# A change to a kernel

A Trainium2 kernel in raw Bass. Each change is traced through the code before it is run; then its result is given, and at the end why.

## The inputs

From the reference program:

~~~python
D_MODEL = 1024
BATCH = 1
SEQ = 256
DEPTH = 1
ATT_HEADS = 16
ATT_KV_HEADS = 2
ATT_HEAD_DIM = 64
WINDOW = 128
ROPE_DIM = ATT_HEAD_DIM // 4
ROPE_THETA = 500000.0
ML_HEADS = 8
ML_QK_DIM = 64
ML_V_DIM = 128
ML_CHUNK = 64
GATE_CAP = 15.0
PEER_HEADS = 8
PEER_KEY_DIM = 128
N_KEYS = 128
N_EXPERTS = N_KEYS * N_KEYS
PEER_TOPK = 16
PEER_TOKEN_BLOCK = 128
EPS = 1e-6
ATT_Q_W = ATT_HEADS * ATT_HEAD_DIM
ATT_KV_W = ATT_KV_HEADS * ATT_HEAD_DIM
ML_QK_W = ML_HEADS * ML_QK_DIM
ML_V_W = ML_HEADS * ML_V_DIM
IN_SPLITS = (ATT_Q_W, ATT_KV_W, ATT_KV_W, ML_QK_W, ML_QK_W, ML_V_W, ML_HEADS, ML_HEADS, ML_V_W, D_MODEL, D_MODEL)
IN_WIDTH = ATT_Q_W + 2 * ATT_KV_W + 2 * ML_QK_W + 2 * ML_V_W + 2 * ML_HEADS + 2 * D_MODEL
SB_HEADS = 8
SB_HEAD_DIM = 64
SB_WIDTH = SB_HEADS * SB_HEAD_DIM
Q_BLOCK = 128
HG_HEADS = 4
HG_KEY_DIM = 128
HG_VAL_DIM = 128
HG_KEY_WIDTH = HG_HEADS * HG_KEY_DIM
HG_WIDTH = HG_HEADS * HG_VAL_DIM
HG_CHUNK = 64
MIX_WIDTH = SB_WIDTH + HG_WIDTH
def setup_inputs(seed=0):
    out = dict(first_inputs(seed))
    for name, value in second_inputs(seed + 1).items():
        if name != "x":
            out[name + "_2"] = value
    return out
def setup_inputs(seed=0):
    import zlib
    import numpy as np
    out = dict(_drawn_inputs(seed))
    spreads = {}
    factors = {'ml_i_bias': 8.0,
     'q_norm_gain': 6.15,
     'k_norm_gain': 6.124,
     'attn_sinks': 28.399,
     'ml_out_norm_gain': 3.222,
     'norm1_g_2': 4.511,
     'q_norm_g_2': 25.824,
     'k_norm_g_2': 27.954,
     'lb_table_2': 3.214,
     'hg_norm_g_2': 8.0,
     'norm2_g_2': 13.508}
    for name, (base, spread) in spreads.items():
        noise = np.random.default_rng([zlib.crc32(name.encode()), seed]).standard_normal(out[name].shape)
        drawn = base * np.exp(spread * noise) if base else spread * noise
        out[name] = __import__('jax').numpy.asarray(drawn.astype(out[name].dtype))
    for name, factor in factors.items():
        out[name] = (out[name] * factor).astype(out[name].dtype)
    return out
~~~

## The kernel

This version passes the check below. Parts that the changes do not touch are left out, as marked.

~~~python
from contextlib import ExitStack
import numpy as np
import concourse.bass as bass
from concourse import mybir
F32 = mybir.dt.float32
R32 = mybir.dt.float32r
U32 = mybir.dt.uint32
I32 = mybir.dt.int32
ALU = mybir.AluOpType
ACT = mybir.ActivationFunctionType
AX = mybir.AxisListType.X
P = 128
S = 256
NB = S // P
D = 1024
KT = D // P
EPS = 1e-6
NEG = -1e30
AH, AKV, AD = 16, 2, 64
# ... lines 20 to 22 left out
MH, MQ, MV = 8, 64, 128
CAP = 15.0
PH, NKEY, TOPK = 8, 128, 16
# ... lines 26 to 40 left out
HH, HK, HV = 4, 128, 128
LEVELS = (1, 2, 4, 8, 16, 32, 64, 128)
ATT_GROUPS = ((0, 0, 8), (0, 8, 8), (1, 0, 4), (1, 4, 4), (1, 8, 4), (1, 12, 4))
NATT = len(ATT_GROUPS)
ABANK = (3, 0, 1, 2)
SBW = SH * SD
HGW = HH * HV
FF = -(-8 * D // (3 * 256)) * 256
W2N = 3 * SBW + 2 * HH * HK + 2 * HGW + 2 * D
CW = 512
LB = 3
PICKS = NB * PH * TOPK
ARENA_ROWS = 7
XN_ROW = 12
LOG_EXP = "natural_log_exp_and_others"
# ... lines 56 to 64 stand in the diff
PI_IN = 3.1415925
def inv_freq():
    return (np.float32(ROPE_THETA) ** (-np.arange(0, ROPE, 2, dtype=np.float32) / np.float32(ROPE))).astype(np.float32)
def build(nc, a, out):
    ctx = ExitStack()
    with ctx:
        def sb(name, shape, dt=F32):
            return ctx.enter_context(nc.sbuf_tensor(name, shape, dt))
        made = {}
        def sem(name):
            if name not in made:
                made[name] = ctx.enter_context(nc.semaphore(name))
            return made[name]
# ... lines 78 to 83 left out
        xres = sb("xres", [P, NB, D])
        with ExitStack() as shared:
            xn = shared.enter_context(nc.sbuf_tensor("xn", [P, NB, D], F32))
        hT_lo = sb("hT_lo", [P, KT, S], R32)
        hT_hi = sb("hT_hi", [P, KT, S], R32)
# ... lines 89 to 91 left out
        ps = ctx.enter_context(nc.psum_tensor("ps", [P, 8, 512], F32))
# ... lines 93 to 107 left out
        ident = sb("ident", [P, P])
# ... lines 109 to 114 left out
        gcol = sb("gcol", [P, 4, KT])
# ... lines 116 to 125 left out
        rr = sb("rr", [P, NB])
# ... lines 127 to 162 left out
        def probs_of(k):
            b, _, n = ATT_GROUPS[k]
# ... lines 165 to 184 left out
        x3n = h2
# ... lines 186 to 194 left out
        wgt = sb("wgt", [P, 2, TOPK])
        diag = sb("diag", [P, 4, P])
        gsum = sb("gsum", [P, 2, PR])
        def at(first, *shape, dt=F32):
            return Area(first).take(*shape, dt=dt)
        qk2 = at(0, NB, 2 * SBW)
# ... lines 201 to 204 left out
        hv = at(11264, NB, HGW)
        hq = at(12288, HH, S)
        hf = at(13312, HH, S)
        hg = at(14336, HH, S)
        key = at(15360, HH, S)
        xlev = at(17408, 2, HH * S)
        AT = at(19456, NB, HH, P)
        ATx = at(20480, HH, P)
        xlev2 = at(20992, 2, HH * S)
        xl = [xlev[:, 0, :], xlev[:, 1, :], xlev2[:, 0, :], xlev2[:, 1, :]]
# ... lines 215 to 220 stand in the diff
        ohgT_hi = at(5120, HGW // P, S, dt=R32)
        ohgT_lo = at(6144, HGW // P, S, dt=R32)
        osq = at(15360, NB, HH, P)
        orr = at(13312, NB, HH, P)
        rbc = at(17408, S)
        sqj = at(18432, NB, 4, S)
        sqx = Area().take(NB, 4, S)
        mixT2_hi = at(10240, KT, S, dt=R32)
        mixT2_lo = at(12288, KT, S, dt=R32)
# ... lines 230 to 239 left out
        lbt = sb("lbt", [P, 2, HH])
        lbs = sb("lbs", [P, 5, HH])
# ... lines 242 to 253 left out
        def pick_row(k, first, n):
            if k in ARENA_PICKS:
                return rows_a[:, ARENA_PICKS.index(k), first:first + n]
            if k == XN_ROW:
                return xn[:].rearrange("p a b -> p (a b)")[:, first:first + n]
            return rows_w[:, RING_ROWS.index(k), first:first + n]
# ... lines 260 to 265 left out
        chunks = []
# ... lines 267 to 287 left out
        NPEER = len(chunks)
# ... lines 289 to 314 left out
        FLAT = ("down", "branch_sb", "branch_hg")
# ... lines 316 to 332 left out
        def split_units(n, g):
            cols = HALF if chunks[n][0] in FLAT else chunks[n][1][g].shape[2] + (2 * MH if n == 0 else 0)
# ... lines 335 to 339 left out
        def upper_parts(act, n, g, first=0):
            for u, t, cols in split_units(n, g)[first:]:
                if n in (0, NPEER) and g == 0 and t.start == 0:
                    act.wait_ge(sem(f"unit_loaded{n}"), 16)
                else:
                    act.wait_ge(slot_sem(n, g), loads[n, g])
                if n == 0 and t.start == 0:
                    act.wait_ge(sem("gate_cols"), 16)
                if u >= 4:
                    act.wait_ge(sem("unit_used"), u - 3)
                act.activation(hi_of(n, u)[:, t, 0:cols], raw_half(n, g)[:, t, 0:cols], ACT.Copy).then_inc(sem("hi_ready"), 1)
                if n == NPEER and g == 0 and first == 0:
                    break
        def lower_parts(pool, n, g):
            for u, t, cols in split_units(n, g):
                pool.wait_ge(sem("hi_ready"), u + 1)
                pool.tensor_tensor(lo_of(n, u)[:, t, 0:cols], raw_half(n, g)[:, t, 0:cols], hi_of(n, u)[:, t, 0:cols].bitcast(F32),
                                   ALU.subtract).then_inc(sem("lo_ready"), 1)
# ... lines 358 to 370 left out
        for k in range(NATT + 3):
            after1[ATT0 + k].append(("attend", k))
        for j in range(MH // 2 + 1):
            after1[MEM0 + j].append(("memory", j))
        after1[N1H + 1].append(("turn_hm", 0))
        BATCHES = SH // 2
        NLEV = len(LEVELS)
# ... lines 378 to 383 stand in the diff
            after2[REST0 + k].append(("rest", k))
        for k in range(NLEV + 1):
            after2[LEV0 + k].append(("level", k))
        for k in range(BATCHES):
            after2[REST0 + 2 + k].append(("osb", k))
        after2[LEV0 + NLEV + 2].append(("read", 0))
        after2[LEV0 + NLEV + 3].append(("squares", 0))
        halves2 = halves_of(NPEER, N2)
        @block.sync
        def _(sp):
            for b in range(NB):
                sp.dma_start(xres[:, b, :], a["x"][b * P:(b + 1) * P, :]).then_inc(sem(f"x_loaded{b}"), 16)
            for n, (nm, views) in enumerate(chunks):
# ... lines 397 to 401 left out
                if n == NO1:
                    sp.wait_ge(sem("in_turned"), TURNED_HM + 4)
# ... lines 404 to 407 left out
                for g, v in enumerate(views):
# ... lines 409 to 412 left out
                    if nm == "down":
                        to = raw_half(n, g).rearrange("p (r t) c -> p r (t c)", r=2)
                    elif nm in FLAT:
                        to = raw_half(n, g).rearrange("p t c -> p (t c)").rearrange("p (t c) -> p t c", c=CW)
                    else:
                        to = raw_half(n, g)[:, :, 0:v.shape[2]]
                    if n in (0, NPEER) and g == 0:
                        sp.dma_start(to[:, 0:KU, :], v[:, 0:KU, :]).then_inc(sem(f"unit_loaded{n}"), 16)
                        to, v = to[:, KU:KT, :], v[:, KU:KT, :]
                        if n == NPEER:
                            sp.wait_ge(sem(f"row{TOPK - 1}"), 16 * NB * PH)
                    sp.dma_start(to, v).then_inc(slot_sem(n, g), 16)
# ... lines 425 to 428 left out
            for b in range(NB):
                for e in range(2):
                    es = slice(e * CW, (e + 1) * CW)
                    sp.wait_ge(sem("x5_ready"), 2 * b + e + 1)
                    sp.dma_start(out[b * P:(b + 1) * P, es], xres[:, b, es]).then_inc(sem("stored"), 16)
            sp.wait_ge(sem("stored"), NB * 2 * 16)
        @block.gpsimd
        def _(pool):
            step = [0]
            def link(ins):
                step[0] += 1
                ins.then_inc(sem("pool_step"), 1)
                pool.wait_ge(sem("pool_step"), step[0])
# ... lines 442 to 498 left out
            for g in range(NB * PH):
# ... lines 500 to 503 left out
                for k in range(TOPK):
# ... lines 505 to 508 left out
                    elif k == 8:
                        lower_parts(pool, *halves1[-1])
                        pool.wait_ge(sem("r_ready"), R_X2 + 2)
                    elif k == 9:
                        pool.wait_ge(sem("unit_used"), unit[NPEER - 1, 1] + 2)
# ... lines 514 to 516 left out
            for n, g in halves_of(NPEER, NFFN) + ffn_halves:
                lower_parts(pool, n, g)
        @block.tensor
        def _(pe):
            n_half = [0]
            def begin_half(evac, first, apart=0):
                h = n_half[0]
                if h - first >= LB + apart:
                    pe.wait_ge(sem(evac), h - first - LB + 1 - apart)
                elif h - first >= LB:
# ... lines 527 to 533 stand in the diff
                        pe.wait_ge(sem("mixed"), mixed + ts.stop // 2)
                    hi, lo = hi_of(n, u), lo_of(n, u)
                    for t in range(ts.start, ts.stop):
                        if fresh is not None:
                            pe.wait_ge(sem("in_low"), fresh + max(t + 1, 2))
                        for j in range(2):
# ... lines 540 to 546 stand in the diff
                            for e, (still, moving) in enumerate(parts):
                                ins = pe.matmul(to, still, moving, start=(t == 0 and (j == 0 or n == 0) and e == 0), stop=(t == KT - 1 and e == 2),
                                                skip_group_check=True)
                    ins.then_inc(sem("unit_used"), 1)
            pe.wait_ge(sem("ident_ready"), 1)
            for b in range(NB):
                for t in range(KT):
                    if t % (KT // 2) == 0:
                        pe.wait_ge(sem("xn_ready"), 2 * b + t // (KT // 2) + 1)
                    ins = pe.transpose(ps[:, 4 + t // 2, (t % 2) * S + b * P:(t % 2) * S + (b + 1) * P], xn1[:, b, t * P:(t + 1) * P], ident[:])
                    if b and t % 2:
                        ins.then_inc(sem("in_turned"), 1)
# ... lines 559 to 623 left out
            def memory(j):
                if j >= 1:
                    w = MV + 1
                    for g in (2 * j - 2, 2 * j - 1):
# ... lines 628 to 630 left out
                        bank = ps[:, 6 + g % 2, :]
# ... lines 632 to 636 left out
                if j < MH // 2:
# ... lines 638 to 642 left out
                    for i in range(2):
                        r = slice(i * MQ, (i + 1) * MQ)
                        bank = ps[:, 4 + i, :]
# ... lines 646 to 648 left out
            def turn_hm(_):
                for t in range(KT):
# ... lines 651 to 653 left out
                    if t % 2:
                        ins.then_inc(sem("in_turned"), 1)
            def turn_x2(i):
# ... lines 657 to 660 left out
                ins.then_inc(sem("in_turned"), 1)
            do = {"turn_qk": turn_qk, "attend": attend, "gate_rows": gate_rows, "spread": spread, "memory": memory, "turn_hm": turn_hm}
# ... lines 663 to 692 left out
            def first_query(n, g):
                for j in range(2):
                    to = ps[:, ABANK[3 * j], 0:S]
                    js = slice(j * P, (j + 1) * P)
                    for u, ts, cols in split_units(n, g):
                        if j == 0:
                            pe.wait_ge(sem("lo_ready"), u + 1)
                        hi, lo = hi_of(n, u), lo_of(n, u)
                        for t in range(ts.start, ts.stop):
                            if j == 0:
                                pe.wait_ge(sem("in_low"), LOW_X2 + max(t + 1, 2))
# ... lines 704 to 710 left out
                        if j and ts.start == 0:
                            pe.wait_ge(sem("sk_loaded"), 32)
                            pe.wait_ge(sem("q_evac"), 1)
                            for p in range(2):
                                half = slice(p * (P // 2), (p + 1) * (P // 2))
                                ins = pe.matmul(ps[:, 6 + p, 0:NKEY], qpT[half, 0, 0:P], sk[half, 0, :], start=True, stop=True)
                            ins.then_inc(sem("key_scores"), 1)
            for r, (n, g) in enumerate(halves_of(NQUERY, NPEER)):
                if r:
                    split_half(n, g, False, ps[:, ABANK[r], :])
                else:
                    first_query(n, g)
# ... lines 723 to 734 stand in the diff
                pe.wait_ge(sem("scr_ready"), NB * NR + 1)
                acc = ps[:, 6 - 2 * b:8 - 2 * b, :]
                for c in range(2):
                    ins = pe.matmul(acc[:, c, :], ident[:], xres[:, b, c * CW:(c + 1) * CW], start=True, stop=True)
                for p in range(b * PICKS // NB, min((b + 1) * PICKS // NB, PICKS - 1)):
                    pe.wait_ge(sem("diag_ready"), p + 1)
                    for c in range(2):
                        ins = pe.matmul(acc[:, c, :], diag[:, p % 4, :], pick_row(p % TOPK, D + c * CW, CW),
# ... lines 743 to 750 stand in the diff
                for j in range(8):
                    for b in range(NB):
                        ins = pe.transpose(ps[:, 4 + j // 2, (j % 2) * S + b * P:(j % 2) * S + (b + 1) * P],
                                           qk2[:, b, j * P:(j + 1) * P], ident[:])
                ins.then_inc(sem("sb_turned"), 1)
            def z_scores(k):
# ... lines 757 to 766 left out
            def rest(k):
# ... lines 768 to 776 left out
            def osb(k):
# ... lines 778 to 786 left out
            def level(k):
                if k == 0:
                    pe.wait_ge(sem("key_ready"), 1)
                    pe.wait_ge(sem("p2_evac"), 8)
# ... lines 791 to 807 left out
            def read(_):
                pe.wait_ge(sem("level_taken"), NLEV + 1)
                pe.wait_ge(sem("p2_evac"), 12)
                pe.wait_ge(sem("logw_ready"), BATCHES)
                for b in range(NB):
                    for h in range(HH):
                        o = ps[:, 4 + b, h * P:(h + 1) * P]
                        hs_ = slice(h * P, (h + 1) * P)
                        ins = pe.matmul(o, hv[:, b, hs_], AT[:, b, h, :], start=(h == 0), stop=(b == 0), skip_group_check=True)
                        if b:
                            ins = pe.matmul(o, hv[:, 0, hs_], ATx[:, h, :], start=False, stop=True, skip_group_check=True)
                ins.then_inc(sem("o_done"), 1)
            def squares(_):
                pe.wait_ge(sem("osq_ready"), NB)
                for b in range(NB):
# ... lines 823 to 831 stand in the diff
            pe.wait_ge(sem("osb_split"), BATCHES)
            for v, (x_hi, x_lo) in enumerate(((osbT_hi, osbT_lo), (ohgT_hi, ohgT_lo))):
                if v:
                    pe.wait_ge(sem("ohg_ready"), 1)
                for g in range(2):
                    for u, _, _ in split_units(N2 + v, g):
                        pe.wait_ge(sem("lo_ready"), u + 1)
                        hi, lo = [w[:, u // 2 % 2].rearrange("p a c -> p (a c)").rearrange("p (t c) -> p t c", c=CW) for w in (w_hi, w_lo)]
                        for j in range(4):
                            to = ps[:, 4 * v + 2 * g + j // 2, (j % 2) * S:(j % 2 + 1) * S]
                            js = slice(j * P, (j + 1) * P)
# ... lines 843 to 848 left out
            def turn_sum(i):
# ... lines 850 to 853 left out
                ins.then_inc(sem("in_turned"), 1)
# ... lines 855 to 859 left out
            def last_down(c):
# ... lines 861 to 865 left out
                hi, lo = [v[:, w].rearrange("p (r t) c -> p r (t c)", r=2) for v in (w_hi, w_lo)]
# ... lines 867 to 874 left out
            def down(c):
                n, g = down_half[c]
                pe.wait_ge(sem("hid_ready"), c + 1)
                for u, _, _ in split_units(n, g):
                    j = u % 2
                    pe.wait_ge(sem("lo_ready"), u + 1)
                    hi, lo = [w[:, u // 2 % 2].rearrange("p (r t) c -> p r (t c)", r=2)[:, j, :] for w in (w_hi, w_lo)]
# ... lines 882 to 889 left out
            for c, n in enumerate(ffn_chunk):
                if c >= 2:
                    pe.wait_ge(sem("hid_ready"), c - 1)
                for g in range(2):
                    split_half(n, g, False, ps[:, (2 * c + g) % 4, :], fresh=None if c or g else LOW_X4)
                    if c == 0 and g == 0:
                        pe.wait_ge(sem("r4_ready"), 1)
                        pe.wait_ge(sem("in_low"), LOW_X4 + 2)
# ... lines 898 to 904 left out
        def _(act):
            step = [0]
            def link(ins):
                step[0] += 1
                ins.then_inc(sem("act_step"), 1)
                act.wait_ge(sem("act_step"), step[0])
            for t, v in (("pos", pos_i[:]), ("freq", freq[:])):
                act.dma_start(v, a[t]).then_inc(sem("pos_loaded"), 16)
            act.dma_start(gcol[:], a["gcol"]).then_inc(sem("gain_loaded"), 16)
            act.dma_start(raw_half(0, 0)[:, :, HALF:HALF + 2 * MH], w1[:, :, MI0:MO0]).then_inc(sem("gate_cols"), 16)
            act.preload_act_table_set(LOG_EXP)
            act.wait_ge(sem("ident_ready"), 1)
            for b in range(NB):
# ... lines 918 to 920 left out
                act.activation(rr[:, b:b + 1], ms[:, b:b + 1], ACT.Exp, scale=-0.5).then_inc(sem("r_ready"), 1)
            upper_parts(act, 0, 0)
            act.wait_ge(sem("gain_loaded"), 16)
            for t in range(KT):
                act.wait_ge(sem("in_turned"), t // 2 + 1)
                act.activation(hT_hi[:, t, :], ps[:, 4 + t // 2, (t % 2) * S:(t % 2 + 1) * S], ACT.Copy, scale=gcol[:, 0, t:t + 1]).then_inc(sem("in_hi"), 1)
# ... lines 927 to 930 left out
            def leave1(n, g):
# ... lines 932 to 935 left out
                bank = ps[:, (h + 2) % LB, :]
                col = c * CW + g * HALF
                by_block = bank.rearrange("p (b c) -> p b c", b=NB)
                if nm == "kv":
                    act.activation(p1[:, :, AV0:MQ0], ps[:, 2:4, AKV * AD:HALF], ACT.Copy)
                    act.activation(p1[:, :, MQ0:MQ0 + 2 * MH], ps[:, 2:4, HALF:HALF + 2 * MH], ACT.Copy).then_inc(sem("gates_left"), 1)
# ... lines 942 to 944 left out
                if nm == "aq":
                    act.activation(sq, bank, ACT.Square).then_inc(sem("qk_squared"), 1)
# ... lines 947 to 959 left out
            def sines(_):
# ... lines 961 to 963 left out
                act.activation(gt[:, 2:4, :, :], gt[:, 0:2, :, :], ACT.Tanh, scale=1.0 / CAP).then_inc(sem("gates_tanh"), 1)
# ... lines 965 to 970 left out
            def turn_qk(b):
                act.wait_ge(sem("qk_turned"), b + 1)
                for j in range(2):
                    act.activation(qT[:, 4 * j:4 * j + 4, b * P:(b + 1) * P], ps[:, 4 + j, :].rearrange("p (a b) -> p a b", a=4), ACT.Copy,
                                   scale=qkcol[:, 0:1])
                act.activation(kT[:, :, b * P:(b + 1) * P], ps[:, 6, 0:S].rearrange("p (a b) -> p a b", a=2), ACT.Copy,
                               scale=qkcol[:, 1:2]).then_inc(sem("qkT_ready"), 1)
# ... lines 978 to 1015 left out
            def memory(j):
                for h in (2 * j - 2, 2 * j - 1):
                    act.wait_ge(sem("num_done"), h + 1)
                    bank = ps[:, 6 + h % 2, 0:2 * (MV + 1)].rearrange("p (a b) -> p a b", a=2)
# ... lines 1020 to 1024 left out
            def hm_root(_):
# ... lines 1026 to 1028 left out
                act.activation(den[:, 2, :, :], den[:, 2, :, :], ACT.Exp, scale=-0.5).then_inc(sem("hm_root"), 1)
# ... lines 1030 to 1056 left out
            for t in range(KT):
                act.wait_ge(sem("in_turned"), TURNED_HM + t // 2 + 1)
                act.activation(hmT_hi[:, t, :], ps[:, 4 + t // 2, (t % 2) * S:(t % 2 + 1) * S], ACT.Copy,
                               scale=mlgain[:, t:t + 1]).then_inc(sem("in_hi"), 1)
            upper_parts(act, *halves1[N1H + 3])
            def upper_mix1(k):
                act.wait_ge(sem("mixed_sum"), k + 1)
                act.activation(mixT_hi[:, 2 * k:2 * k + 2, :], ps[:, 4 + k, :].rearrange("p (a b) -> p a b", a=2), ACT.Copy).then_inc(sem("mixed_hi"), 1)
            def upper_x2(i):
                act.wait_ge(sem("in_turned"), TURNED_X2 + i + 1)
                for t in (2 * i, 2 * i + 1):
                    act.activation(hT_hi[:, t, :], ps[:, 4 + i, (t % 2) * S:(t % 2 + 1) * S], ACT.Copy, scale=gcol[:, 1, t:t + 1]).then_inc(sem("in_hi"), 1)
            def squares_x2(i):
                act.wait_ge(sem("x2_ready"), i + 1)
                for b in range(NB):
                    act.activation(sqx[:, b, i, :], xres[:, b, i * HALF:(i + 1) * HALF], ACT.Square, accum_out=ssq[:, b, i:i + 1]).then_inc(sem("x_sq"), 1)
            def leave_query(q, h, n):
                act.activation(qpT[:, h:h + n, :], ps[:, ABANK[q], 0:n * S].rearrange("p (a b) -> p a b", a=n), ACT.Copy).then_inc(sem("q_evac"), 1)
# ... lines 1075 to 1097 left out
            act.activation(scr[0][:, 0, :, :], ps[:, 6:8, 0:NKEY], ACT.Copy).then_inc(sem("scr_ready"), 1)
            squares_x2(2)
            squares_x2(3)
            def leave_scores(r):
# ... lines 1102 to 1104 left out
                act.activation(scr[r // NR][:, h + first:h + PR, :, :].rearrange("p h q k -> p q h k"),
                               ps[:, 4 + 2 * (r % 2):6 + 2 * (r % 2), first * NKEY:PR * NKEY].rearrange("p q (h k) -> p q h k", k=NKEY),
                               ACT.Copy).then_inc(sem("scr_ready"), 1)
            for r, (n, g) in enumerate(halves_of(NQUERY, NPEER)):
# ... lines 1109 to 1116 left out
                if r == 0:
# ... lines 1118 to 1122 left out
                    act.activation(rr[:], ms[:], ACT.Exp, scale=-0.5).then_inc(sem("r_ready"), 1)
            for r in range(NR, NB * NR):
                leave_scores(r)
            act.wait_ge(sem("r_ready"), R_X2 + 1)
            def gate_exp(r):
                act.wait_ge(sem("best_shifted"), r + 1)
                x = gates[:, r * PR * TOPK:(r + 1) * PR * TOPK]
                act.activation(x, x, ACT.Exp, scale=rr[:, r // NR:r // NR + 1]).then_inc(sem("best_exp"), 1)
            def weights_of(g, k, n):
# ... lines 1132 to 1140 left out
                for i in range(k, k + n):
# ... lines 1142 to 1144 left out
                    act.activation(diag[:, p % 4, :], ident[:], ACT.Copy, scale=wgt[:, o, i:i + 1]).then_inc(sem("diag_ready"), 1)
            def leave_first(_):
                act.wait_ge(sem("row_free"), PICKS // NB)
                act.activation(xres[:, 0, :], ps[:, 6:8, :].rearrange("p a b -> p (a b)"), ACT.Copy).then_inc(sem("x3_left"), 1)
                act.wait_ge(sem("x3_left"), 1)
                act.activation(h2[:, 0, :], xres[:, 0, :], ACT.Square, accum_out=ssq[:, 0, 0:1]).then_inc(sem("x3_sq"), 1)
                act.wait_ge(sem("x3_sq"), 1)
# ... lines 1152 to 1160 stand in the diff
                if g % PR == 0:
                    act.wait_ge(sem("gates_ready"), g // PR + 1)
                k = 0
                for n in gelu_steps(g):
                    weights_of(g, k, n)
                    k += n
                    if g == PH and k == n:
                        leave_first(0)
                    if g == PH + 4 and k == n:
                        for t in range(KT):
                            upper_x3(0, t)
                if g % PR == 0 and g // PR + 1 < NB * NR:
# ... lines 1173 to 1186 stand in the diff
                h = 2 * c + g
                act.wait_ge(sem("unit_used"), unit[n, g] + 2)
                bank = ps[:, h % LB, :]
                bank2 = bank.rearrange("p (a b) -> p a b", a=2)
# ... lines 1191 to 1197 stand in the diff
                    ins = act.activation(hv[:, :, cols], by_block, ACT.Copy)
                elif nm == "g2":
                    t = 2 * (h - 14)
                    ins = act.activation(sg2[t // KT][:, t % KT:t % KT + 2, :], bank2, ACT.Copy)
                else:
                    dst = {"hq": hq, "hf": hf, "hg": hg}[nm]
                    ins = act.activation(dst[:, 2 * g:2 * g + 2, :], bank2, {"hq": ACT.Silu, "hf": ACT.Sigmoid, "hg": ACT.Copy}[nm])
                ins.then_inc(sem("p2_evac"), 1)
            def turn_sb(_):
                act.wait_ge(sem("sb_turned"), 1)
                for j in range(4):
                    ins = act.activation(qkT2[:, 2 * j:2 * j + 2, :], ps[:, 4 + j, :].rearrange("p (a b) -> p a b", a=2), ACT.Copy,
                                         scale=sbgain[:, j // 2:j // 2 + 1])
# ... lines 1211 to 1221 left out
            def soft(k):
# ... lines 1223 to 1225 left out
                act.activation(e, e, ACT.Exp, scale=-1.0).then_inc(sem("soft_exp"), 1)
# ... lines 1227 to 1239 left out
            def osb(k):
                act.wait_ge(sem("osb_done"), k + 1)
                act.activation(osbT_hi[:, k, :], ps[:, 3, 0:S], ACT.Copy).then_inc(sem("osb_hi"), 1)
            def squares(_):
                act.wait_ge(sem("o_done"), 1)
                for b in range(NB):
                    act.activation(osq[:, b, :, :], ps[:, 4 + b, :].rearrange("p (a b) -> p a b", a=HH), ACT.Square).then_inc(sem("osq_ready"), 1)
            def hg_gate(_):
                act.wait_ge(sem("p2_evac"), 14)
                act.activation(hg, hg, ACT.Silu).then_inc(sem("hg_ready"), 1)
            def o_scale(_):
                act.wait_ge(sem("osq_summed"), 1)
                act.preload_act_table_set(LOG_EXP)
                for b in range(NB):
                    ins = act.activation(orr[:, b, :, :], ps[:, 6 + b, :].rearrange("p (a b) -> p a b", a=HH), ACT.Ln, scale=1.0 / HV, bias=eps_col[:, 0:1])
                link(ins)
                act.activation(orr, orr, ACT.Exp, scale=-0.5).then_inc(sem("o_scaled"), 1)
            def gates2(_):
                act.wait_ge(sem("p2_evac"), len(halves2))
                for v in range(2):
                    act.activation(sg2[v], sg2[v], ACT.Sigmoid).then_inc(sem("g2_ready"), 1)
            def lb_exp(_):
# ... lines 1262 to 1267 stand in the diff
            act2[7].append((log_f, 0))
            for k in range(BATCHES):
                act2[8 + k].append((soft, k))
                act2[REST0 + 1 + k].append((weights, k))
                act2[REST0 + 2 + k].append((osb, k))
            for k in range(NLEV):
                act2[8 + k].append((decay, k))
            act2[12].append((soft_ln, 0))
            act2[18].append((hg_gate, 0))
            act2[19].append((squares, 0))
# ... lines 1278 to 1285 left out
            def upper_mix(k):
                act.wait_ge(sem("mixed_sum"), 4 + k + 1)
                act.activation(mixT2_hi[:, 2 * k:2 * k + 2, :], ps[:, 4 + k, :].rearrange("p (a b) -> p a b", a=2), ACT.Copy).then_inc(sem("mixed_hi"), 1)
            def upper_x4(i):
                act.wait_ge(sem("in_turned"), TURNED_X4 + i + 1)
                for t in (2 * i, 2 * i + 1):
                    act.activation(hT_hi[:, t, :], ps[:, 4 + i, (t % 2) * S:(t % 2 + 1) * S], ACT.Copy, scale=gcol[:, 3, t:t + 1]).then_inc(sem("in_hi"), 1)
            def squares_x4(i):
                act.wait_ge(sem("x4_ready"), i + 1)
                for b in range(NB):
                    act.activation(sqj[:, b, i, :], xres[:, b, i * HALF:(i + 1) * HALF], ACT.Square, accum_out=ssq[:, b, i:i + 1]).then_inc(sem("x_sq"), 1)
# ... lines 1297 to 1319 left out
            act.activation(rr[:], ms[:], ACT.Exp, scale=-0.5).then_inc(sem("r_ready"), 1)
            act.wait_ge(sem("rbc_done"), 1)
            act.activation(rbc, ps[:, 4, 0:S], ACT.Copy).then_inc(sem("rbc_ready"), 1)
            def hidden_hi(c):
# ... lines 1324 to 1326 left out
                act.activation(hid_hi[:, c % 4, :, :], ps[:, (2 * c + 1) % 4, :].rearrange("p (a b) -> p a b", a=2), ACT.Copy).then_inc(sem("hid_hi"), 1)
# ... lines 1328 to 1338 left out
        def _(dve):
            step = [0]
            def link(ins):
                step[0] += 1
                ins.then_inc(sem("dve_step"), 1)
                dve.wait_ge(sem("dve_step"), step[0])
# ... lines 1345 to 1358 left out
            for b in range(NB):
                dve.wait_ge(sem("r_ready"), b + 1)
# ... lines 1361 to 1363 left out
            for t in range(KT):
                dve.wait_ge(sem("in_hi"), t // 2 * 2 + 2)
                dve.scalar_tensor_tensor(out=hT_lo[:, t, :], in0=ps[:, 4 + t // 2, (t % 2) * S:(t % 2 + 1) * S], scalar=gcol[:, 0, t:t + 1],
                                         in1=hT_hi[:, t, :].bitcast(F32), op0=ALU.mult, op1=ALU.subtract).then_inc(sem("in_low"), 1)
# ... lines 1368 to 1380 left out
            def qk_squares(i):
                n = NB * (4 if i else AKV)
                dve.wait_ge(sem("qk_squared"), i + 1)
                dve.tensor_reduce(hst[:, 0, 0:n], sq[:, 0:n * AD].rearrange("p (h d) -> p h d", d=AD), AX, ALU.add).then_inc(sem("qk_ms"), 1)
            def qk_rotate(i):
                n = 4 if i else AKV
                bank = ps[:, (i + 2) % LB, :].rearrange("p (b c) -> p b c", b=NB) if i else ps[:, 2:4, 0:AKV * AD]
                first = (i - 1) * HALF if i else AK0
                to = p1[:, :, first:first + n * AD].rearrange("p b (h d) -> p b h d", d=AD)
# ... lines 1390 to 1428 left out
            for j in range(4):
                bank = ps[:, 4 + j, :].rearrange("p (h b c) -> p h b c", h=2, b=2)
# ... lines 1431 to 1496 left out
            def gate_att(k):
                bank = ps[:, ABANK[k], :].rearrange("p (a b) -> p a b", a=2)
# ... lines 1499 to 1502 left out
            for t in range(KT):
                dve.wait_ge(sem("in_hi"), HI_HM + t // 2 * 2 + 2)
                dve.scalar_tensor_tensor(out=hmT_lo[:, t, :], in0=ps[:, 4 + t // 2, (t % 2) * S:(t % 2 + 1) * S], scalar=mlgain[:, t:t + 1],
                                         in1=hmT_hi[:, t, :].bitcast(F32), op0=ALU.mult, op1=ALU.subtract).then_inc(sem("in_low"), 1)
            for k in range(4):
                gate_att(k)
            def mix_low(k):
                dve.wait_ge(sem("mixed_hi"), k + 1)
                t = slice(2 * k, 2 * k + 2)
                dve.tensor_tensor(mixT_lo[:, t, :], ps[:, 4 + k, :].rearrange("p (a b) -> p a b", a=2),
                                  mixT_hi[:, t, :].bitcast(F32), ALU.subtract).then_inc(sem("mixed"), 1)
            for k, (n, g) in enumerate(halves_of(NML, NO1)):
                t = slice(2 * k, 2 * k + 2)
                bank = ps[:, 4 + k, :].rearrange("p (a b) -> p a b", a=2)
                dve.wait_ge(sem("unit_used"), unit[n, g] + 2)
                link(dve.tensor_tensor(sgm[:, t, :], bank, sgm[:, t, :], ALU.mult))
                dve.tensor_tensor(bank, ps[:, ABANK[k], :].rearrange("p (a b) -> p a b", a=2), sgm[:, t, :], ALU.add).then_inc(sem("mixed_sum"), 1)
# ... lines 1520 to 1522 left out
            def add_half(i, n, g, ready, bank):
                dve.wait_ge(sem("unit_used"), unit[n, g] + 2)
                x = xres[:, :, i * HALF:(i + 1) * HALF]
                dve.tensor_tensor(x, x, ps[:, bank, :].rearrange("p (b c) -> p b c", b=NB), ALU.add).then_inc(sem(ready), 1)
            def lower_x2(i):
                for t in (2 * i, 2 * i + 1):
                    dve.wait_ge(sem("in_hi"), HI_X2 + 2 * i + 2)
                    dve.scalar_tensor_tensor(out=hT_lo[:, t, :], in0=ps[:, 4 + i, (t % 2) * S:(t % 2 + 1) * S], scalar=gcol[:, 1, t:t + 1],
                                             in1=hT_hi[:, t, :].bitcast(F32), op0=ALU.mult, op1=ALU.subtract).then_inc(sem("in_low"), 1)
# ... lines 1532 to 1605 left out
                    route_best(r, 1)
                else:
                    route_rows(r)
            def finish_gates(r):
                dve.wait_ge(sem("best_exp"), r + 1)
                link(dve.tensor_reduce(gsum[:, 0, :], gate4[:, r, :, :], AX, ALU.add))
                link(dve.reciprocal(gsum[:, 1, :], gsum[:, 0, :]))
# ... lines 1613 to 1622 stand in the diff
                for half in range(2):
                    route_keys(0, half, (h, h + 1))
                route_pairs(0, (h, h + 1))
                for half in range(2):
                    route_best(0, half, (h, h + 1))
                route_rows(0, (h, h + 1))
            dve.wait_ge(sem("r_ready"), R_X2 + 1)
            dve.wait_ge(sem("sk_loaded"), 32)
            for b in range(NB):
                ins = dve.scalar_tensor_tensor(out=h2[:, b, :], in0=xres[:, b, :], scalar=rr[:, b:b + 1], in1=n2row, op0=ALU.mult, op1=ALU.mult)
            ins.then_inc(sem("r_ready"), 1)
            dve.wait_ge(sem("r_ready"), R_X2 + 2)
            for g in range(NB * PH):
# ... lines 1636 to 1638 left out
                for k in range(TOPK):
# ... lines 1640 to 1643 left out
                    if g == NB * PH - 1 and k in (XN_ROW + 1, XN_ROW + 2):
                        dve.wait_ge(sem("row_free"), PICKS - TOPK + XN_ROW + 1)
                        for t in range(KU * (k - XN_ROW - 1), KU * (k - XN_ROW)):
                            lower_x3(0, t)
                    if k % 4 == 3 and o == 0 and r + 1 < NB * NR:
                        route_part(r + 1, k // 4)
                if g == PH + 1:
                    dve.wait_ge(sem("r_ready"), R_X3 + 1)
                    for c in range(2):
                        dve.tensor_scalar(x3n[:, 0, c * CW:(c + 1) * CW], xres[:, 0, c * CW:(c + 1) * CW], rr[:, 0:1], None,
                                          ALU.mult).then_inc(sem("r3_ready"), 1)
            dve.wait_ge(sem("last_weight"), 1)
# ... lines 1656 to 1674 stand in the diff
            link(dve.reciprocal(lbs[:, 4, :], lbs[:, 3, :]))
            link(dve.tensor_tensor(lbs[:, 0, :], lbs[:, 1, :], lbs[:, 4, :], ALU.mult))
            link(dve.tensor_scalar(lbs[:, 3, :], lbs[:, 0, :], -1.0, 1.0, ALU.mult, ALU.add))
            dve.tensor_scalar(lbs[:, 4, :], lbs[:, 3, :], -1.0, None, ALU.mult).then_inc(sem("lb_ready"), 1)
            dve.wait_ge(sem("p2_evac"), 4)
            for b in range(NB):
                sqs = zm.rearrange("p k a b -> p (k a b)")[:, b * 2 * SBW:(b + 1) * 2 * SBW]
                link(dve.tensor_tensor(sqs, qk2[:, b, :], qk2[:, b, :], ALU.mult))
                link(dve.tensor_reduce(hst2[:, 0, b, :], sqs.rearrange("p (h d) -> p h d", d=SD), AX, ALU.add))
            dve.tensor_scalar(hst2[:, 0, :, :], hst2[:, 0, :, :], 1.0 / SD, EPS, ALU.mult, ALU.add).then_inc(sem("sb_ms"), 1)
# ... lines 1685 to 1691 left out
            dve.wait_ge(sem("p2_evac"), 6)
# ... lines 1693 to 1707 left out
            def diff(k):
# ... lines 1709 to 1712 left out
                if L <= 32:
                    dve.tensor_tensor(x, b, b[:, :, L - 1:L].broadcast_to([P, HH * S // (2 * L), 2 * L]), ALU.subtract).then_inc(sem("diff_ready"), 1)
                    return
                n = HH * S // P
                if L == 64:
                    dve.tensor_copy(x[:, :, L:P], b[:, :, L:P])
                    dve.tensor_tensor(x[:, :, 0:L], b[:, :, 0:L], b[:, :, L - 1:L].broadcast_to([P, n, L]), ALU.subtract).then_inc(sem("diff_ready"), 1)
# ... lines 1720 to 1725 left out
                dve.tensor_tensor(x[:, :, 0, :], b[:, :, 0, :], ctot.unsqueeze(2).broadcast_to([P, HH, 64]), ALU.subtract).then_inc(sem("diff_ready"), 1)
# ... lines 1727 to 1743 left out
            def soft_max(_):
                dve.wait_ge(sem("sp_ln"), 1)
                fz = "p k a b -> p (k a b)"
                dve.scalar_tensor_tensor(out=sp_.rearrange(fz), in0=zm.rearrange(fz), scalar=0.0, in1=sp_.rearrange(fz), op0=ALU.max, op1=ALU.add).then_inc(sem("sp_ready"), 1)
            def log_w(k):
                dve.wait_ge(sem("rest_done"), k + 1)
                dve.tensor_tensor(zm[:, k, :, :], zm[:, k, :, :], ps[:, 4:6, 0:3 * P], ALU.subtract).then_inc(sem("logw_ready"), 1)
            def osb_low(k):
                dve.wait_ge(sem("osb_hi"), k + 1)
                dve.tensor_tensor(osbT_lo[:, k, :], ps[:, 3, 0:S], osbT_hi[:, k, :].bitcast(F32), ALU.subtract).then_inc(sem("osb_split"), 1)
            dve.wait_ge(sem("p2_evac"), 8)
# ... lines 1755 to 1795 left out
            for v in range(2):
                dve.wait_ge(sem("g2_ready"), v + 1)
                for k in range(4):
# ... lines 1799 to 1801 left out
                    bank = ps[:, 4 * v + k, :].rearrange("p (a b) -> p a b", a=2)
# ... lines 1803 to 1812 left out
                                                  mixT2_hi[:, ti_, :].bitcast(F32), ALU.subtract).then_inc(sem("mixed"), 1)
            def lower_x4(i):
                for t in (2 * i, 2 * i + 1):
                    dve.wait_ge(sem("in_hi"), HI_X4 + 2 * i + 2)
                    dve.scalar_tensor_tensor(out=hT_lo[:, t, :], in0=ps[:, 4 + i, (t % 2) * S:(t % 2 + 1) * S], scalar=gcol[:, 3, t:t + 1],
                                             in1=hT_hi[:, t, :].bitcast(F32), op0=ALU.mult, op1=ALU.subtract).then_inc(sem("in_low"), 1)
# ... lines 1819 to 1826 left out
            dve.wait_ge(sem("r_ready"), R_X4 + 1)
# ... lines 1828 to 1891 left out
~~~

## The check

Each version is built for the chip and then run in the instruction-level simulator with its race detector on. The run must end, and the outputs must be finite and agree with the reference within bounds. A version can fail by a data race, a semaphore race, a deadlock, NaN or inf, wrong values, a read of memory that it has not written, or a refusal by the build. The simulator fills memory that was never written with NaN and refuses most reads of bytes that still belong to an earlier tile.

## Change 1, to the kernel above

~~~diff
--- before.py
+++ after.py
@@ -56,9 +56,9 @@
 HALF = CW // 2
 SLOTS = 2
 KU = KT // 2
-TURNED_HM, TURNED_X2, TURNED_X3, TURNED_X4 = 4, 8, 12, 20
-HI_HM, HI_X2, HI_X3, HI_X4 = 8, 16, 24, 40
-LOW_HM, LOW_X2, LOW_X3, LOW_X4 = 8, 16, 24, 32
+TURNED_HM, TURNED_X2, TURNED_X3, TURNED_X4 = 4, 8, 12, 24
+HI_HM, HI_X2, HI_X3, HI_X4 = 8, 16, 24, 48
+LOW_HM, LOW_X2, LOW_X3, LOW_X4 = 8, 16, 24, 40
 R_X2, R_X3, R_X4 = 2, 4, 6
 TWO_PI_PARTS = (6.28125, 0.0019352436065673828, 6.357301884918343e-08)
 MAGIC = 12582912.0
@@ -215,6 +215,9 @@
         bsum = at(16384, HH * S)
         ctot = at(3072, HH)
         sg2 = [at(0, KT, S), at(8192, KT, S)]
+        x3w_hi = at(12288, KT, P, dt=R32)
+        x3w_lo = at(13312, KT, P, dt=R32)
+        x3s = at(14336, D)
         osbT_hi = at(3072, SBW // P, S, dt=R32)
         osbT_lo = at(16384, SBW // P, S, dt=R32)
         ohgT = at(20992, NB, HH, P)
@@ -378,6 +381,7 @@
         LEV0 = 9
         REST0 = 14
         after2 = [[] for _ in range(2 * (N2 - NPEER))]
+        after2[1].append(("turn_scaled", 0))
         after2[6].append(("turn_sb", 0))
         for k in range(BATCHES):
             after2[7 + k].append(("z", k))
@@ -527,7 +531,7 @@
                     pe.wait_ge(sem("qk_left"), h - first - LB + 1)
                 n_half[0] += 1
                 return ps[:, (h - first + (2 if apart else 0)) % LB, :]
-            def split_half(n, g, tok, bank, x_hi=hT_hi, x_lo=hT_lo, mixed=None, fresh=None):
+            def split_half(n, g, tok, bank, x_hi=hT_hi, x_lo=hT_lo, mixed=None, fresh=None, plain=False):
                 for u, ts, cols in split_units(n, g):
                     pe.wait_ge(sem("lo_ready"), u + 1)
                     if mixed is not None:
@@ -540,7 +544,8 @@
                             js = slice(j * P, (j + 1) * P)
                             if tok:
                                 to = bank[:, j * cols:(j + 1) * cols] if n else ps[:, 2 + j, 0:cols]
-                                parts = ((x_hi[:, t, js], hi[:, t, 0:cols]), (x_hi[:, t, js], lo[:, t, 0:cols]), (x_lo[:, t, js], hi[:, t, 0:cols]))
+                                x_h, x_l = (x3w_hi[:, t, :], x3w_lo[:, t, :]) if plain and j else (x_hi[:, t, js], x_lo[:, t, js])
+                                parts = ((x_h, hi[:, t, 0:cols]), (x_h, lo[:, t, 0:cols]), (x_l, hi[:, t, 0:cols]))
                             else:
                                 to = bank[:, j * S:(j + 1) * S]
                                 parts = ((hi[:, t, js], x_hi[:, t, :]), (hi[:, t, js], x_lo[:, t, :]), (lo[:, t, js], x_hi[:, t, :]))
@@ -723,12 +728,25 @@
                 key_scores(r)
             for r in range(NR, NB * NR):
                 key_scores(r)
-            def turn_scaled(b):
-                pe.wait_ge(sem("r3_ready"), 2 * b + 1)
+            def turn_first(_):
                 for t in range(KT):
-                    if t == KT // 2:
-                        pe.wait_ge(sem("r3_ready"), 2 * b + 2)
-                    ins = pe.transpose(ps[:, t // 2, (t % 2) * S + b * P:(t % 2) * S + (b + 1) * P], x3n[:, b, t * P:(t + 1) * P], ident[:])
+                    if t % KU == 0:
+                        pe.wait_ge(sem("r3_ready"), t // KU + 1)
+                    ins = pe.transpose(ps[:, t // 2, (t % 2) * S:(t % 2) * S + P], x3n[:, 0, t * P:(t + 1) * P], ident[:])
+                    if t % 2:
+                        ins.then_inc(sem("in_turned"), 1)
+            def turn_plain(_):
+                for t in range(KT):
+                    if t % KU == 0:
+                        pe.wait_ge(sem("x3_ready"), t // KU + 1)
+                    ins = pe.transpose(ps[:, t // 2, (t % 2) * S + P:(t % 2 + 1) * S], xres[:, 1, t * P:(t + 1) * P], ident[:])
+                    if t % 2:
+                        ins.then_inc(sem("in_turned"), 1)
+            def turn_scaled(_):
+                for t in range(KT):
+                    if t % KU == 0:
+                        pe.wait_ge(sem("r3_ready"), 2 + t // KU + 1)
+                    ins = pe.transpose(ps[:, 6 + t // KU, (t % KU) * P:(t % KU + 1) * P], x3s[:, t * P:(t + 1) * P], ident[:])
                     if t % 2:
                         ins.then_inc(sem("in_turned"), 1)
             for b in range(NB):
@@ -743,8 +761,8 @@
                                         start=False, stop=True, skip_group_check=True)
                     ins.then_inc(sem("row_free"), 1)
                     if p == PICKS // NB + 3 * TOPK:
-                        turn_scaled(0)
-            turn_scaled(1)
+                        turn_first(0)
+            turn_plain(0)
             def turn_sb(_):
                 pe.wait_ge(sem("sb_normed"), 1)
                 pe.wait_ge(sem("masks2_ready"), 1)
@@ -823,9 +841,12 @@
                     ins = pe.matmul(ps[:, 6 + b, :], ones[:], osq[:, b, :, :], start=True, stop=True)
                 ins.then_inc(sem("osq_summed"), 1)
             f = n_half[0]
-            do = {"turn_sb": turn_sb, "z": z_scores, "rest": rest, "osb": osb, "level": level, "read": read, "squares": squares}
+            do = {"turn_scaled": turn_scaled, "turn_sb": turn_sb, "z": z_scores, "rest": rest, "osb": osb, "level": level, "read": read, "squares": squares}
             for i, (n, g) in enumerate(halves2):
-                split_half(n, g, chunks[n][0] in ("qk", "v", "hv"), begin_half("p2_evac", f), fresh=None if i else LOW_X3)
+                if i == 4:
+                    pe.wait_ge(sem("in_low"), LOW_X3 + 2 * KT)
+                split_half(n, g, chunks[n][0] in ("qk", "v", "hv"), begin_half("p2_evac", f), fresh=None if i else LOW_X3,
+                           plain=chunks[n][0] == "qk")
                 for what, k in after2[i]:
                     do[what](k)
             pe.wait_ge(sem("p2_evac"), len(halves2))
@@ -1152,9 +1173,12 @@
                 link(act.activation(ms[:, 0:1], ssq[:, 0, 0:1], ACT.Ln, scale=1.0 / D, bias=eps_col[:, 0:1]))
                 act.activation(rr[:, 0:1], ms[:, 0:1], ACT.Exp, scale=-0.5).then_inc(sem("r_ready"), 1)
             def upper_x3(b, t):
-                act.wait_ge(sem("in_turned"), TURNED_X3 + 4 * b + t // 2 + 1)
-                bs = slice(b * P, (b + 1) * P)
-                act.activation(hT_hi[:, t, bs], ps[:, t // 2, (t % 2) * S + b * P:(t % 2) * S + (b + 1) * P], ACT.Copy,
+                act.wait_ge(sem("in_turned"), TURNED_X3 + (8 + t // KU * 2 + 2 if b else t // 2 + 1))
+                bank = ps[:, 6 + t // KU, (t % KU) * P:(t % KU + 1) * P] if b else ps[:, t // 2, (t % 2) * S:(t % 2) * S + P]
+                act.activation(hT_hi[:, t, b * P:(b + 1) * P], bank, ACT.Copy, scale=gcol[:, 2, t:t + 1]).then_inc(sem("in_hi"), 1)
+            def upper_plain(t):
+                act.wait_ge(sem("in_turned"), TURNED_X3 + 4 + t // 2 + 1)
+                act.activation(x3w_hi[:, t, :], ps[:, t // 2, (t % 2) * S + P:(t % 2 + 1) * S], ACT.Copy,
                                scale=gcol[:, 2, t:t + 1]).then_inc(sem("in_hi"), 1)
             gate_exp(0)
             for g in range(NB * PH):
@@ -1173,14 +1197,20 @@
                     gate_exp(g // PR + 1)
             act.wait_ge(sem("row_free"), PICKS - TOPK + XN_ROW + 2)
             upper_parts(act, NPEER, 0)
+            for t in range(KU):
+                upper_plain(t)
+            upper_parts(act, NPEER, 0, 1)
+            for t in range(KU, KT):
+                upper_plain(t)
+            upper_parts(act, NPEER, 1)
             act.preload_act_table_set(LOG_EXP)
             act.wait_ge(sem("x3_sq"), 2)
             link(act.activation(ms[:, 1:2], ssq[:, 1, 0:1], ACT.Ln, scale=1.0 / D, bias=eps_col[:, 0:1]))
             act.activation(rr[:, 1:2], ms[:, 1:2], ACT.Exp, scale=-0.5).then_inc(sem("r_ready"), 1)
-            upper_parts(act, NPEER, 0, 1)
-            for t in range(KT):
-                upper_x3(1, t)
-            upper_parts(act, NPEER, 1)
+            act.wait_ge(sem("r_ready"), R_X3 + 2)
+            def upper_scaled(_):
+                for t in range(KT):
+                    upper_x3(1, t)
             def leave2(n, g):
                 nm = chunks[n][0]
                 c = n - NPEER
@@ -1191,7 +1221,9 @@
                 by_block = bank.rearrange("p (b c) -> p b c", b=NB)
                 cols = slice(g * HALF, (g + 1) * HALF)
                 if nm == "qk":
-                    ins = act.activation(qk2[:, :, c * CW + g * HALF:c * CW + (g + 1) * HALF], by_block, ACT.Copy)
+                    to = qk2[:, :, c * CW + g * HALF:c * CW + (g + 1) * HALF]
+                    act.activation(to[:, 0, :], by_block[:, 0, :], ACT.Copy)
+                    ins = act.activation(to[:, 1, :], by_block[:, 1, :], ACT.Copy, scale=rr[:, 1:2])
                 elif nm == "v":
                     ins = act.activation(v2[:, :, cols], by_block, ACT.Copy)
                 elif nm == "hv":
@@ -1262,6 +1294,7 @@
                 act.wait_ge(sem("lb_shifted"), 1)
                 act.activation(lbs[:, 1:3, :], lbs[:, 1:3, :], ACT.Exp).then_inc(sem("lb_exp"), 1)
             act2 = [[] for _ in halves2]
+            act2[1].append((upper_scaled, 0))
             act2[0].append((lb_exp, 0))
             act2[4].append((sb_root, 0))
             act2[6].append((turn_sb, 0))
@@ -1613,10 +1646,15 @@
                 dve.tensor_tensor(gate4[:, r, :, :], gate4[:, r, :, :], gsum[:, 1, :].unsqueeze(2).broadcast_to([P, PR, TOPK]),
                                   ALU.mult).then_inc(sem("gates_ready"), 1)
             def lower_x3(b, t):
-                dve.wait_ge(sem("in_hi"), HI_X3 + KT * b + t // 2 * 2 + 2)
+                dve.wait_ge(sem("in_hi"), HI_X3 + (2 * KT + t // KU * KU + KU if b else t // 2 * 2 + 2))
                 bs = slice(b * P, (b + 1) * P)
-                return dve.scalar_tensor_tensor(out=hT_lo[:, t, bs], in0=ps[:, t // 2, (t % 2) * S + b * P:(t % 2) * S + (b + 1) * P],
-                                                scalar=gcol[:, 2, t:t + 1], in1=hT_hi[:, t, bs].bitcast(F32), op0=ALU.mult, op1=ALU.subtract)
+                bank = ps[:, 6 + t // KU, (t % KU) * P:(t % KU + 1) * P] if b else ps[:, t // 2, (t % 2) * S:(t % 2) * S + P]
+                return dve.scalar_tensor_tensor(out=hT_lo[:, t, bs], in0=bank, scalar=gcol[:, 2, t:t + 1], in1=hT_hi[:, t, bs].bitcast(F32),
+                                                op0=ALU.mult, op1=ALU.subtract)
+            def lower_plain(t):
+                dve.wait_ge(sem("in_hi"), HI_X3 + KT + t // 2 * 2 + 2)
+                dve.scalar_tensor_tensor(out=x3w_lo[:, t, :], in0=ps[:, t // 2, (t % 2) * S + P:(t % 2 + 1) * S], scalar=gcol[:, 2, t:t + 1],
+                                         in1=x3w_hi[:, t, :].bitcast(F32), op0=ALU.mult, op1=ALU.subtract).then_inc(sem("in_low"), 1)
             dve.wait_ge(sem("masks2_ready"), 1)
             link(dve.memset(dots[:], 0.0))
             for h in range(PR):
@@ -1656,19 +1694,21 @@
             dve.wait_ge(sem("row_free"), PICKS - 1)
             for c in range(2):
                 cs_ = slice(c * CW, (c + 1) * CW)
-                ins = dve.scalar_tensor_tensor(out=xres[:, 1, cs_], in0=pick_row(TOPK - 1, D + c * CW, CW), scalar=wgt[:, 1, TOPK - 1:TOPK],
-                                               in1=ps[:, 4 + c, :], op0=ALU.mult, op1=ALU.add)
-            link(ins)
+                dve.scalar_tensor_tensor(out=xres[:, 1, cs_], in0=pick_row(TOPK - 1, D + c * CW, CW), scalar=wgt[:, 1, TOPK - 1:TOPK],
+                                         in1=ps[:, 4 + c, :], op0=ALU.mult, op1=ALU.add).then_inc(sem("x3_ready"), 1)
+            for t in range(KT):
+                lower_plain(t)
+            dve.wait_ge(sem("x3_ready"), 2)
             dve.tensor_tensor_reduce(x3j.rearrange("p a b -> p (a b)"), xres[:, 1, :], xres[:, 1, :], 1.0, 0.0, ALU.mult, ALU.add,
                                      ssq[:, 1, 0:1]).then_inc(sem("x3_sq"), 1)
             dve.wait_ge(sem("r_ready"), R_X3 + 2)
             for c in range(2):
-                dve.tensor_scalar(x3n[:, 1, c * CW:(c + 1) * CW], xres[:, 1, c * CW:(c + 1) * CW], rr[:, 1:2], None,
+                dve.tensor_scalar(x3s[:, c * CW:(c + 1) * CW], xres[:, 1, c * CW:(c + 1) * CW], rr[:, 1:2], None,
                                   ALU.mult).then_inc(sem("r3_ready"), 1)
+            link(dve.tensor_tensor(lbs[:, 0, :], lbt[:, 0, :], lbt[:, 1, :], ALU.max))
+            dve.tensor_tensor(lbs[:, 1:3, :], lbt[:], lbs[:, 0:1, :].broadcast_to([P, 2, HH]), ALU.subtract).then_inc(sem("lb_shifted"), 1)
             for t in range(KT):
                 lower_x3(1, t).then_inc(sem("in_low"), 1)
-            link(dve.tensor_tensor(lbs[:, 0, :], lbt[:, 0, :], lbt[:, 1, :], ALU.max))
-            dve.tensor_tensor(lbs[:, 1:3, :], lbt[:], lbs[:, 0:1, :].broadcast_to([P, 2, HH]), ALU.subtract).then_inc(sem("lb_shifted"), 1)
             dve.memset(AT, 0.0)
             dve.wait_ge(sem("lb_exp"), 1)
             link(dve.tensor_tensor(lbs[:, 3, :], lbs[:, 1, :], lbs[:, 2, :], ALU.add))
~~~

### Trace

1. Hunks in order.
 - Constants: TURNED_X4 20 to 24, HI_X4 40 to 48, LOW_X4 32 to 40.
 - Arena: `x3w_hi` at 12288, `x3w_lo` at 13312, `x3s` at 14336, 1024 words each.
 - `after2[1]` gains turn_scaled.
 - `split_half` gains `plain`, which takes block 1 from x3w.
 - PE: turn_first (banks 0-3, columns 0:P of each S group), turn_plain (same banks, columns P:2P), turn_scaled (banks 6, 7). turn_plain(0) follows the peer loop.
 - PE main loop: wait `in_low` at i == 4; plain for qk.
 - ACT: upper_x3 remapped, upper_plain new, weight splits reordered around it, upper_scaled in `act2[1]`, qk evacuation of block 1 scaled by `rr[:, 1:2]`.
 - DVE: lower_x3 remapped, lower_plain new, `x3_ready` replaces a link, x3s replaces x3n block 1, the lb lines move ahead of lower_x3(1).

2. Do the counts agree? `in_turned` starts this phase at 12. turn_first gives four (16), turn_plain four (20), turn_scaled four (24), equal to TURNED_X4. `in_hi`: 24 + 8 + 8 + 8 = 48 = HI_X4. `in_low`: lower_x3(0, t) has no increment, lower_plain adds 8 (32), lower_x3(1, t) adds 8 (40) = LOW_X4. `r_ready` is 2, then 3, 4 by R_X3, then 5 and 6; R_X4 stays 6. All agree.

3. Individual waits. upper_plain(0) waits 12+4+0+1 = 17, the t = 1 transpose of turn_plain; upper_plain(7) waits 20. upper_x3(1, 0) waits 12+8+2 = 22, the t = 3 transpose of turn_scaled; t = 4 waits 24. lower_plain(0) waits in_hi 34, lower_plain(7) 40. lower_x3(1, 0) waits 24+16+4 = 44, t = 7 waits 48. For b = 0 the formulas are the former ones. Each wait names the last producer it needs.

4. Is a PSUM bank shared by two engines at once? In turn_plain, bank 0 receives t = 0 and 1 before 17 is reached, so ACT reads after both writes. DVE reads bank 0 at in_hi 34, after both ACT reads. PE has gone on to banks 1 to 3. The old block 0 reads of these banks: DVE's lower_x3(0) stands before the xres lines, and turn_plain waits for `x3_ready` from those, so they are over; ACT's were awaited through in_hi. DVE's c = 1 line reads bank 5, untouched by turn_plain. In turn_scaled, bank 6 gets t = 0..3 and ACT waits 22; DVE then waits for all four ACT copies of that bank. No overlap.

5. Does the first half write over transposes still being read? Half 0 takes bank 0. Its t = 0 waits in_low 24 + max(1, 2) = 26, that is lower_plain(0) and (1), the last readers of bank 0. t = 7 waits 32, so half 1 (bank 1) and half 2 (bank 2) find theirs free. Half 3 takes bank 0 again after p2_evac 1. Banks 6 and 7 last held acc of block 0, read by leave_first on ACT; turn_scaled waits r3_ready 3, which lies behind ACT's later rr. Their next printed PE writer, turn_sb, follows half 6, after the i == 4 wait for in_low 40.

6. Arithmetic. For qk, block 1 uses x3 times gain without rr, and leave2 multiplies block 1 by `rr[:, 1:2]`, after `act.wait_ge(sem("r_ready"), R_X3 + 2)`. The factor is per token, tokens are partitions in a tok half, so the product is the same. Block 0 keeps x_hi. From i == 4 block 1 of hT is used, scaled by x3s; i == 4 waits 24 + 16 = 40. The first halves that need it are those from i == 4, as p2_evac 4 marks the end of qk. The `start` for j = 0 at t = 0 clears the bank's bits, as the Trainium skill's PSUM page states, so j = 1 overwrites first. Nothing stale enters.

7. Halves 1 to 3 read hT block 0 while ACT and DVE fill block 1 after turn_scaled: disjoint bytes.

8. New SBUF regions against later tenants. x3w_hi is hq, x3w_lo is hf, x3s is hg. Those are written by leave2 behind the unit_used of a half beyond qk. PE completes in order, so halves 0-3 and turn_scaled are over; DVE's reads were awaited by in_low. The squares of `zm` come after p2_evac 4. Each is closed.

9. Against earlier tenants. Seven gathered rows of 2048 words would fill 14336 words, so the last may lie under x3w. ACT's first x3w write follows x3_ready 1, behind `dve.wait_ge(sem("row_free"), PICKS - 1)`. Only pick 15's second half, read by the c = 1 line, may still be open. Suppose it lies in that row: it spans 13824 to 14336, and lower_plain(4..7) writes there after in_hi 38, whose chain goes through x3_ready 2. Ordered. Where x3j lies is left out.

10. The moved weight split: `upper_parts(act, NPEER, 0, 1)` used to follow x3_sq 2, and now follows upper_plain(0..3), which needs x3_ready 1 only. If pick 15 shared that unit's w_hi or w_lo bytes, the c = 1 read would be unordered. The first unit of the same buffer is split at row_free 254, after pick 13, which points to that buffer holding row 13 or earlier. RING_ROWS is left out, so this is not proved. `upper_parts(act, NPEER, 1)` follows upper_plain(7), hence x3_ready 2, hence after the last row is read.

11. Deadlock. ACT: unit, plain 0-3, unit, plain 4-7, two units, then x3_sq 2. DVE: xres, lower_plain (needs ACT's copies only), reduce, r_ready, x3s, lb_shifted, then lower_x3(1). ACT's lb_exp in act2[0] needs lb_shifted, which now precedes the DVE wait for upper_scaled in act2[1]. Without that move there would be a cycle; with it none. PE turn_scaled needs r3_ready 3 and 4, given before any DVE wait on it. Half 3 needs p2_evac 1, from ACT's leave2 of half 0, which needs only half 0. ACT's order of upper_parts in its loop is left out.

12. DVE hazards on itself: the removed link is replaced by `dve.wait_ge(sem("x3_ready"), 2)` before the reduce; lower_plain does not read xres. x3s is transposed after r3_ready 3 and 4, two halves matching KU tiles. turn_plain reads xres block 1 columns 0:512 after x3_ready 1, and the rest after 2. Operands are legal: one PSUM input each, fp32 transposes, R32 pairs in matmul.

13. Weighing: every count, bank and order on the printed lines closes. The riskiest access is the second unit's split beside pick 15's last read, supported by the row_free 254 wait but not settled; for x3w itself `x3_ready` closes it. The forecast is a pass, with a data race as the leading alternative.

Verdict before the run: it passes the check (chance of passing: 75 in 100).

### Result

The version passed the check. It also gave the right result on a Trainium2 chip.

## Why change 1 passed

A near version failed with a data race:

~~~text
PsumBankConflict: PSUM bank conflict (core 0): Activation READ(ps) and the earlier PE WRITE(ps) both use PSUM bank 6, partitions 0-31, and nothing orders them: the earlier instruction is PE instruction #2854 and engine Activation is only synchronized with PE instructions through #2852.
Prior Instruction I-5145 :  PE Matmult out=[dt.float32@ps_set+3456:[[4096, 128], [1, 128]]] in=[dt.float32@ident_set:[[128, 128], [1, 128]], dt.float32@arena_set+14720:[[23808, 128], [1, 128]]] start_tensor_calc=True stop_tensor_calc=True is_transpose=True tile_size=(128, 128) tile_position=(0, 0)  update:S[in_turned]++1
[cut]
~~~

From that version to this one:

~~~diff
--- before.py
+++ after.py
@@ -1174,5 +1174,5 @@
                 act.activation(rr[:, 0:1], ms[:, 0:1], ACT.Exp, scale=-0.5).then_inc(sem("r_ready"), 1)
             def upper_x3(b, t):
-                act.wait_ge(sem("in_turned"), TURNED_X3 + 8 * b + t // 2 + 1)
+                act.wait_ge(sem("in_turned"), TURNED_X3 + (8 + t // KU * 2 + 2 if b else t // 2 + 1))
                 bank = ps[:, 6 + t // KU, (t % KU) * P:(t % KU + 1) * P] if b else ps[:, t // 2, (t % 2) * S:(t % 2) * S + P]
                 act.activation(hT_hi[:, t, b * P:(b + 1) * P], bank, ACT.Copy, scale=gcol[:, 2, t:t + 1]).then_inc(sem("in_hi"), 1)
@@ -1647,5 +1647,5 @@
                                   ALU.mult).then_inc(sem("gates_ready"), 1)
             def lower_x3(b, t):
-                dve.wait_ge(sem("in_hi"), HI_X3 + 2 * KT * b + t // 2 * 2 + 2)
+                dve.wait_ge(sem("in_hi"), HI_X3 + (2 * KT + t // KU * KU + KU if b else t // 2 * 2 + 2))
                 bs = slice(b * P, (b + 1) * P)
                 bank = ps[:, 6 + t // KU, (t % KU) * P:(t % KU + 1) * P] if b else ps[:, t // 2, (t % 2) * S:(t % 2) * S + P]
~~~

The easiest place to break is the packed PSUM layout of `turn_scaled`. It writes four P-wide transposes into one bank, `ps[:, 6 + t // KU, ...]`, and increments `in_turned` on odd t only. Bank 6 is therefore complete at the second increment, 12 + 8 + 2 = 22, and bank 7 at 24. `upper_x3` waits for exactly those values through `t // KU * 2 + 2`.

The near version waited for `8 * b + t // 2 + 1`, which is 21 at t = 0. That covers the t = 1 transpose while t = 2 and 3 still write bank 6. The message fits: the PE output at ps+3456 is 6·512 + 384, its input at arena+14720 is 14336 + 384, so it is t = 3. Activation was synchronized only through #2852, two PE instructions before it, the t = 1 transpose.

The deciding rule is in the PSUM page: two engines may not touch one bank and quadrant at once, whatever the columns, and the message applies it. The other differing line does the same for DVE against ACT: `in_hi` 42 would leave ACT's copies of t = 2 and 3 open, and 44 does not. That half was not run apart.

`turn_plain` keeps two transposes per bank, so waits by pairs suffice there. Bank 0 is reused only after `in_low` reaches 26, and x3w is written only behind `x3_ready`.

The trace in hindsight. The forecast was right. Steps 3 and 4 decided it: they recount 22 and 24 for `upper_x3`, 44 and 48 for `lower_x3`, and the near run fails where the first of these waits is short.

Step 7 is false in "Halves 1 to 3 read hT block 0 while ACT and DVE fill block 1": `turn_scaled` is issued after half 1, so only halves 2 and 3 can overlap the fill. Its conclusion stands.

Step 10 left open whether the second unit's split meets pick 15's row, since `RING_ROWS` is left out; step 9 left the place of `x3j` open. The pass shows no race there in the simulator. The cycle named in step 11 without the moved `lb_shifted` lines follows from the code but was not run.

To carry over. When a change packs more transposes into one PSUM bank, recompute each reader's semaphore threshold for the last write into that bank, not for the columns it reads, and do the same between the two reading engines.
